# A change to a kernel

A Trainium2 kernel in raw Bass. Each change is traced through the code before it is run; then its result is given, and at the end why.

## The inputs

From the reference program:

~~~python
D_MODEL = 1024
BATCH = 1
SEQ = 1024
DEPTH = 1
ATTN_HEADS = 8
ATTN_KV_GROUPS = 2
HEAD_DIM = 64
IDX_HEADS = 4
IDX_DIM = 64
TOPK_MAX = 256
Q_BLOCK = 128
NUM_BUCKETS = 32
MAX_DISTANCE = 128
HGRN_HEADS = 4
HGRN_DIM = 128
HGRN_CHUNK = 64
CONV_W = 512
CONV_K = 3
D_FF = 4 * D_MODEL
ATTN_W = ATTN_HEADS * HEAD_DIM
KV_W = ATTN_KV_GROUPS * HEAD_DIM
HGRN_W = HGRN_HEADS * HGRN_DIM
N_BRANCH = 3
EPS = 1e-6
SPLITS = (ATTN_W, KV_W, KV_W,
          IDX_HEADS * IDX_DIM, IDX_DIM, IDX_HEADS,
          HGRN_W, HGRN_W, HGRN_W, HGRN_W,
          CONV_W, CONV_W, CONV_W,
          N_BRANCH * D_MODEL)
D_IN_PROJ = sum(SPLITS)
MLA_HEADS = 4
QK_NOPE_DIM = 128
QK_ROPE_DIM = 64
QK_DIM = QK_NOPE_DIM + QK_ROPE_DIM
V_HEAD_DIM = 128
Q_LORA_RANK = 512
KV_LORA_RANK = 256
MLA_WIDTH = MLA_HEADS * V_HEAD_DIM
ROPE_THETA = 10000.0
POOL_WINDOWS = (2, 4, 8, 16)
POOL_GROUPS = len(POOL_WINDOWS)
POOL_WIDTH = D_MODEL - MLA_WIDTH
POOL_GROUP_DIM = POOL_WIDTH // POOL_GROUPS
def setup_inputs(seed=0):
    out = dict(first_inputs(seed))
    for name, value in second_inputs(seed + 1).items():
        if name != "x":
            out[name + "_2"] = value
    return out
def setup_inputs(seed=0):
    import zlib
    import numpy as np
    out = dict(_drawn_inputs(seed))
    spreads = {}
    factors = {'q_norm_g': 8.0,
     'k_norm_g': 8.0,
     'hgrn_norm_g': 8.0,
     'ln_mlp_g': 3.107,
     'q_norm_g_2': 8.0,
     'kv_norm_g_2': 8.0,
     'ln_b_2': 2.87}
    for name, (base, spread) in spreads.items():
        noise = np.random.default_rng([zlib.crc32(name.encode()), seed]).standard_normal(out[name].shape)
        drawn = base * np.exp(spread * noise) if base else spread * noise
        out[name] = __import__('jax').numpy.asarray(drawn.astype(out[name].dtype))
    for name, factor in factors.items():
        out[name] = (out[name] * factor).astype(out[name].dtype)
    return out
~~~

## The kernel

This version passes the check below. Parts that the changes do not touch are left out, as marked.

~~~python
from contextlib import ExitStack
import numpy as np
import concourse.bass as bass
from concourse import mybir
F32 = mybir.dt.float32
F32R = mybir.dt.float32r
I32 = mybir.dt.int32
ACT = mybir.ActivationFunctionType
ALU = mybir.AluOpType
AX = mybir.AxisListType
P = 128
S = 1024
D = 1024
NT = D // P
NB = S // P
# ... lines 16 to 21 left out
HG_HEADS = 4
LEVELS = 7
CONV_T = 4
# ... lines 25 to 33 left out
N_QK, N_CONV, N_HG, N_GATE = 9, 12, 16, 24
# ... lines 35 to 43 left out
FIRST = {}
# ... lines 45 to 58 left out
def shape_constants():
# ... lines 60 to 94 left out
    masks = np.zeros((P, LEVELS + 1, P), np.int32)
    for lv in range(LEVELS):
        m = 64 >> lv
        same = (i[:, None] // (2 * m)) == (i[None, :] // (2 * m))
        masks[:, lv, :] = same & ((i[:, None] // m) % 2 == 0) & ((i[None, :] // m) % 2 == 1)
    masks[:, LEVELS, :] = np.eye(P, dtype=np.int32)
# ... lines 101 to 103 left out
for _name, _w in (("ln_mix", 8), ("ln_mlp", 8), ("hg_norm", 1), ("q_norm", 1), ("k_norm", 1), ("conv", 12),
                  ("pool_scale", 4), ("q_norm_2", 4), ("kv_norm_2", 2), ("ln_g", 8), ("ln_b", 8)):
    SMALL[_name] = (_c, _w)
    _c += _w
N_SMALL = _c
def attention_uses(st, heads):
    uses, n = [("qk", st, 0)], NB * heads
    for i in range(n + 3):
        uses += [("qk", st, i + 1)] * (i + 1 < n)
# ... lines 113 to 123 stand in the diff
def misc_plan():
    uses = [("stat", "x"), "iwT"]
    uses += [("idx", b, h) for b in range(2, NB) for h in range(IDX_HEADS)]
    uses += ["vT"] + [("bias", h) for h in range(HEADS)]
    uses += [key for key in GATE_PHASE if key[0] != "G"]
    uses += attention_uses(0, HEADS)
    uses += ["ss1"]
    uses += [("pool", g) for g in range(4)]
    uses += [("stat", "xq"), ("stat", "xkv"), ("swap", 0), ("swap", 1), ("swap", 2)]
    uses += [("v2T", h) for h in range(MLA_HEADS)]
    uses += attention_uses(1, MLA_HEADS)
    uses += ["mu", ("stat", "var")]
    plan, ready, free = {}, [0, 0], [0, 0]
    for m, key in enumerate(uses):
        s = m % 2
        ready[s] += not (isinstance(key, tuple) and key[0] == "stat")
# ... lines 140 to 142 left out
STATS = [("x", NT)] + [(("qk", j), 1) for j in range(5)] + [(("hg", h), 1) for h in range(HG_HEADS)]
STATS += [("xq", 4), ("xkv", 2), ("var", NT)]
STAT_BASE, STAT_NO = {}, {}
_c = 0
for _i, (_k, _w) in enumerate(STATS):
    STAT_BASE[_k], STAT_NO[_k] = _c, _i
    _c += _w
def build(nc, t):
    with ExitStack() as ctx:
        BASE = 16512
        MISC = misc_plan()
        def sem(name):
            return ctx.enter_context(nc.semaphore(name))
        def at(name, kb, shape, dt=F32):
            return nc.alloc_sbuf_tensor_at(name, shape, dt, offset=BASE + int(kb * 1024))
# ... lines 158 to 165 left out
        V1 = at("V1", 152, [P, NB, P])
# ... lines 167 to 171 left out
        iw = at("iw", 195, [P, NB, IDX_HEADS])
# ... lines 173 to 175 left out
        hmask = at("hmask", 195.5, [P, LEVELS + 1, P], I32)
        rstd = at("rstd", 199.5, [P, S])
        assert 184 * 1024 + N_CST * 4 <= 194.5 * 1024 and N_SMALL * 4 <= 512
        hq = at("hq", 88, [P, 4, S])
        hG = at("hG", 104, [P, S])
        hk = at("hk", 108, [P, S])
        hE = at("hE", 112, [P, 2, S])
        hW = at("hW", 120, [P, 2, S])
        hattn = at("hattn", 128, [P, NB, P])
        hiT = at("hiT", 132, [P, NB, P])
        hkT = at("hkT", 136, [P, NB, P])
# ... lines 187 to 192 stand in the diff
        ysp = at("ysp", 24, [P, 12, 2, S], F32R)
        gates = at("gates", 120, [P, 2, 3, S])
        prod = at("prod", 144, [P, 2, S])
        mixed = at("mixed", 152, [P, NT, S])
        xB = at("xB", 88, [P, NT, S])
        tmpn = at("tmpn", 158, [P, 2, S])
# ... lines 199 to 213 left out
        V2 = at("V2", 40, [P, NB, HALF])
# ... lines 215 to 227 left out
        proj = nc.dram_tensor("proj", (N_CONV + N_HG + N_GATE, P, S), F32, kind="Internal").ap()
        ydram = nc.dram_tensor("ydram", (8, P, S), F32, kind="Internal").ap()
        att_dram = nc.dram_tensor("att_dram", (P, 5 * S), F32, kind="Internal").ap()
        pen_dram = nc.dram_tensor("pen_dram", (P, 4608), F32, kind="Internal").ap()
        skew = nc.dram_tensor("skew", (HEADS, P, 384), F32, kind="Internal")
# ... lines 233 to 238 left out
        unit_out = [sem("unit_out0"), sem("unit_out1")]
        ready = [sem("ready0"), sem("ready1")]
        free = [sem("free0"), sem("free1")]
        spilled = [sem(f"spilled{i}") for i in range(4)]
        squares = sem("squares")
        squares_used = sem("squares_used")
        rstd_ok = sem("rstd_ok")
# ... lines 246 to 257 left out
        toep_in = sem("toep_in")
        parked = sem("parked")
        att_in = sem("att_in")
        pen_in = sem("pen_in")
        gate_ok = sem("gate_ok")
        ss_sq = sem("ss_sq")
# ... lines 264 to 271 stand in the diff
        hk_ok = sem("hk_ok")
        expo = sem("expo")
        decay = sem("decay")
        weighted = sem("weighted")
        hfin = sem("hfin")
        l_ok = sem("l_ok")
# ... lines 278 to 301 left out
        def SM(name, j=0):
            a = SMALL[name][0]
            return small[:, a + j:a + j + 1]
        EPSV = C("rope")[:, 1:2]
        LNEPSV = C("rope")[:, 2:3]
        def mpair(key):
            return pair[2 + MISC[key][0]]
        def wait_ready(eng, key):
            s, r, _ = MISC[key]
            eng.wait_ge(ready[s], r)
        def wait_done(eng, key):
            s, _, f = MISC[key]
            eng.wait_ge(free[s], f + 1)
# ... lines 315 to 320 left out
        def F(key):
            return free[MISC[key][0]]
# ... lines 323 to 334 left out
        def _(sp):
            def load_units(name, first, count, kt):
                src = t[name]
                def body(n, par, hn, rel):
                    if isinstance(n, int) and n < 2:
                        pass
                    else:
                        sp.wait_ge(w_split, n - 1)
                    row = src[rel, :, :] if isinstance(rel, int) else \
                        src[bass.ds(rel, 1), :, :].rearrange("a p n -> p (a n)")
                    sp.dma_start(raw[:, par, 0:kt * P], row).then_inc(w_in[par], 16)
                units(sp, first, count, 2, body)
            sp.dma_start(cst[:, :], t["cst"]).then_inc(consts_in, 16)
            sp.dma_start(small[:, :], t["small"]).then_inc(consts_in, 16)
            sp.dma_start(rb[:, :], t["rel_bias"]).then_inc(consts_in, 16)
            sp.dma_start(hmask[:, :, :].rearrange("p a b -> p (a b)"), t["masks"]).then_inc(consts_in, 16)
            for j in range(NT):
                sp.dma_start(X0[:, j, :], t["xT"][j * P:(j + 1) * P, :]).then_inc(x_in[0], 16)
# ... lines 353 to 359 stand in the diff
                src = bass.AP(skew, h * P * 384 + 127, [[383, P], [1, 256]])
                sp.dma_start(toep[:, h, :], src).then_inc(toep_in, 16)
            for k in range(8):
                if k >= 2:
                    sp.wait_ge(lo_ok, NT + 4 + k - 1)
                sp.dma_start(sq[:, k % 2, :], ydram[k]).then_inc(yin_in[k % 2], 16)
            load_units("w_up", FIRST["up"], N_UP, 4)
            sp.wait_ge(mixed_ok, NT)
            for j in range(NT):
                sp.dma_start(xB[:, j, :], t["xT"][j * P:(j + 1) * P, :]).then_inc(x_in[1], 16)
# ... lines 370 to 375 left out
            for k in range(NT):
                sp.wait_ge(fin_ok, k + 1)
                sp.dma_start(t["outT"][k * P:(k + 1) * P, :], fin[:, k % 2, :]).then_inc(fin_out[k % 2], 16)
            for k in range(2):
                sp.wait_ge(fin_out[k], 16 * (NT // 2))
        @block.gpsimd
        def _(pool):
            def split_units(first, count, kt):
                def body(n, par, hn, rel):
# ... lines 385 to 391 left out
                    nc.gpsimd.tensor_tensor(w_lo[:, par, 0:w], raw[:, par, 0:w],
                                            w_hi[:, par, 0:w].bitcast(F32), ALU.subtract).then_inc(w_split, 1)
# ... lines 394 to 403 left out
        def _(pe):
# ... lines 405 to 434 left out
            def stat(key, name, srcs_n):
                base = STAT_BASE[key]
                wait_room(pe, stat_key(key))
                for k in range(srcs_n):
                    c = base + k
                    pe.wait_ge(squares, c + 1)
# ... lines 441 to 461 left out
            for b in range(2, NB):
                for h in range(IDX_HEADS):
# ... lines 464 to 467 left out
                    for c0 in range(0, P * (b + 1), HALF):
                        c1 = min(c0 + HALF, P * (b + 1))
                        mm = nc.tensor.matmul(mpair(key)[:, c0:c1],
# ... lines 471 to 476 left out
            transposes("vT", lambda c: att[:, 8, c * P:(c + 1) * P], NB)
            for h in range(HEADS):
                key = ("bias", h)
                wait_room(pe, key)
                nc.tensor.matmul(mpair(key)[:, 0:384], rb[:, h:h + 1].broadcast_to([BUCKETS, P]),
                                 C("bucket", BUCKETS), start=True, stop=True).then_inc(R(key), 1)
            products(N_QK, N_CONV + N_HG, 8, hA, lA, 4)
            n = N_IN - N_GATE
            for key in GATE_PHASE:
                h = key[1] if len(key) > 1 else None
                if key[0] == "G":
                    product(n, n % 2, n // 2, 8, hA, lA)
                    n += 1
                elif key[:2] == ("stat", "qk"):
                    stat(("qk", key[2]), "mean64", 1)
# ... lines 492 to 498 stand in the diff
                    if lv < LEVELS:
                        pe.wait_ge(weighted, h * (LEVELS + 1) + lv + 1)
                        ks, qs = hW[:, lv % 2, :], hW[:, lv % 2, :]
                    else:
                        pe.wait_ge(hk_ok, h + 1)
                        ks, qs = hk[:, :], hq[:, 0, :]
                    wait_room(pe, key)
                    for c in range(NB):
                        cc = slice(c * P, (c + 1) * P)
                        mm = nc.tensor.matmul(mpair(key)[:, cc], ks[:, cc], qs[:, cc], start=True, stop=True)
                    mm.then_inc(R(key), 1)
                elif key[0] == "kT":
                    pe.wait_ge(weighted, (h + 1) * (LEVELS + 1))
                    transposes(key, lambda c: hW[:, 1, c * P:(c + 1) * P], NB)
                elif key[0] == "dS":
                    wait_done(pe, ("kT", h))
                    wait_done(pe, ("iT", h))
                    wait_room(pe, key)
                    for c in range(NB - 1):
                        mm = nc.tensor.matmul(mpair(key)[:, c * P:(c + 1) * P], hkT[:, c, :], hiT[:, c, :],
                                              start=True, stop=True)
                    mm.then_inc(R(key), 1)
                elif key[0] == "o":
                    wait_done(pe, ("dS", h))
                    wait_done(pe, ("lv", h, LEVELS))
                    wait_done(pe, ("lv", h, LEVELS - 1))
                    pe.wait_ge(hfin, h + 1)
# ... lines 526 to 533 left out
            def attention(st, heads, dv, buf, logits, values, i0, b0):
                N = NB * heads
                def qk(i):
                    key = ("qk", st, i)
                    wait_room(pe, key)
                    logits(i // heads, i % heads, mpair(key)).then_inc(R(key), 1)
# ... lines 540 to 645 left out
            for r in range(3):
                key = ("swap", r)
                src = qr[:, r, :] if r < 2 else kr[:, :]
# ... lines 649 to 681 left out
        def _(act):
            steps = [0]
            def step(ins):
                steps[0] += 1
                ins.then_inc(act_step, 1)
                act.wait_ge(act_step, steps[0])
            def stat(key, srcs, room, eps=EPSV, src_ok=None):
                base = STAT_BASE[key]
                mk = stat_key(key)
                for k, src in enumerate(srcs):
# ... lines 692 to 696 left out
                    nc.scalar.activation(sq[:, c % 2, :], src, ACT.Square).then_inc(squares, 1)
                act.wait_ge(squares_used, base + len(srcs))
                root(mk, room, eps)
            def root(mk, room, eps):
                if room:
                    act.wait_ge(*room)
                nc.scalar.activation(rstd[:, :], mpair(mk)[:, :], ACT.Ln, bias=eps).then_inc(F(mk), 1)
                wait_done(act, mk)
                nc.scalar.activation(rstd[:, :], rstd[:, :], ACT.Exp, scale=-0.5).then_inc(rstd_ok, 1)
# ... lines 706 to 714 left out
            def read_unit(n, par, hn, dst, func):
                act.wait_ge(unit_mm, n + 1)
                nc.scalar.activation(dst, pair[par][:, :], func).then_inc(unit_out[par], 1)
            for n in range(N_QK):
# ... lines 719 to 724 left out
                if n == 2:
                    c = 0
                    for b in range(2, NB):
                        for h in range(IDX_HEADS):
# ... lines 729 to 732 left out
                            nc.scalar.activation(sq[:, c % 2, 0:w], mpair(("idx", b, h))[:, 0:w], ACT.Relu) \
                              .then_inc(F(("idx", b, h)), 1)
                            c += 1
            wait_ready(act, "vT")
            nc.scalar.copy(V1[:, :, :].rearrange("p a b -> p (a b)"), mpair("vT")[:, :]).then_inc(F("vT"), 1)
            act.wait_ge(idx_used, 6 * IDX_HEADS)
            for h in range(HEADS):
# ... lines 740 to 743 left out
                nc.scalar.mul(sq[:, h % 2, 0:384], mpair(key)[:, 0:384], float(HD) ** 0.5).then_inc(F(key), 1)
                wait_done(act, key)
                act.dma_start(skew.ap()[h], sq[:, h % 2, 0:384]).then_inc(skew_out, 16)
            def spill(first, quads, funcs, peel):
                def quad(i, q):
                    for s in range(4):
                        n = first + s
                        a = i * 4 + n
                        rel = i * 4 + (n - N_QK)
                        if q != 0:
                            act.wait_ge(spilled[s], (i + (first - N_QK) // 4) * 16)
# ... lines 755 to 757 left out
                        dst = proj[rel, :, :] if isinstance(rel, int) else \
                            proj[bass.ds(rel, 1), :, :].rearrange("a p n -> p (a n)")
                        act.dma_start(dst, stage[:, s, :]).then_inc(spilled[s], 16)
                if peel:
                    quad(0, 0)
                with act.Fori(int(peel), quads) as i:
                    quad(i, None)
# ... lines 765 to 781 stand in the diff
                if key[0] == "G":
                    s = (n - N_QK) % 4
                    act.wait_ge(spilled[s], 16 * ((n - N_QK) // 4))
                    read_unit(n, n % 2, n // 2, stage[:, s, :], ACT.Copy)
                    act.wait_ge(unit_out[n % 2], n // 2 + 1)
                    act.dma_start(proj[n - N_QK], stage[:, s, :]).then_inc(spilled[s], 16)
                    n += 1
                    gates_read += 1
                    if gates_read == 2:
                        act.wait_ge(rstd_used, 5)
                        act.dma_start(att_dram, att[:, 3:8, :].rearrange("p a b -> p (a b)")) \
                           .then_inc(parked, 16)
                        act.dma_start(pen_dram, pen[:, :]).then_inc(parked, 16)
                        for s in range(4):
# ... lines 796 to 806 stand in the diff
                elif key[0] == "stat":
                    h = key[2]
# ... lines 809 to 831 stand in the diff
                elif key[0] == "kT":
# ... lines 833 to 838 stand in the diff
                N = NB * heads
                for i in range(N + 1):
                    if i < N:
                        w = n_keys(st, i // heads)
                        act.wait_ge(nm_ok, i0 + i + 1)
                        if i >= 2:
                            act.wait_ge(pT_ps, i0 + i - 1)
                        nc.scalar.activation(buf["Pm"][:, i % 2, 0:w], buf["L"][:, i % 2, 0:w], ACT.Exp,
                                             bias=tiny[:, 12 + i % 4:13 + i % 4],
# ... lines 848 to 855 left out
            for b in (NB - 2, NB - 1):
# ... lines 857 to 897 left out
            def high_x(n, par, hn, rel):
                act.wait_ge(unit_out[par], hn + 1)
                dst, src = tile(actA, rel, 0), tile(xB, rel)
                nc.scalar.copy(dst, src).then_inc(hi_ok, 1)
# ... lines 902 to 930 left out
            for h in range(MLA_HEADS):
# ... lines 932 to 935 left out
                nc.scalar.copy(V2[:, :, h * P:(h + 1) * P],
                               mpair(key)[:, :].rearrange("p (a b) -> p a b", b=P)).then_inc(F(key), 1)
# ... lines 938 to 944 left out
        def _(dve):
            steps = [0]
            def step(ins):
                steps[0] += 1
                ins.then_inc(dve_step, 1)
                dve.wait_ge(dve_step, steps[0])
            V = nc.vector
            def low(c, dst, src, hi):
                dve.wait_ge(hi_ok, c + 1)
                V.tensor_tensor(dst, src, hi.bitcast(F32), ALU.subtract).then_inc(lo_ok, 1)
            def norm_split(c0, q0, tiles, gains, tmp, dst):
                for k in range(len(tiles) + 1):
                    if k < len(tiles):
                        if k >= 2:
                            dve.wait_ge(lo_ok, c0 + k - 1)
                        V.scalar_tensor_tensor(tmp[:, k % 2, :], tiles[k], gains[k], rstd[:, :],
                                               ALU.mult, ALU.mult).then_inc(nrm, 1)
# ... lines 962 to 966 left out
            dve.wait_ge(rstd_ok, 1)
            norm_split(0, 0, [X0[:, j, :] for j in range(NT)], [SM("ln_mix", j) for j in range(NT)], tmpn, actA)
            wait_ready(dve, "iwT")
            V.tensor_scalar(iw[:, :, :], mpair("iwT")[:, :].rearrange("p (a b) -> p a b", b=P)[:, :, 64:68],
                            float(IDX_HEADS) ** -0.5 * float(HD) ** -0.5, None, ALU.mult).then_inc(F("iwT"), 1)
# ... lines 972 to 974 left out
            for b in range(2, NB):
                w = P * (b + 1)
                sc = pen[:, off(b):off(b) + w]
                for h in range(IDX_HEADS):
                    wait_done(dve, ("idx", b, h))
                    src = sq[:, c % 2, 0:w]
                    if h == 0:
                        V.tensor_scalar(sc, src, iw[:, b, h:h + 1], None, ALU.mult).then_inc(idx_used, 1)
# ... lines 983 to 988 left out
                step(V.tensor_tensor(sc[:, w - P:w], sc[:, w - P:w], C("causal"), ALU.add))
# ... lines 990 to 993 left out
            for b in range(2, NB):
# ... lines 995 to 1002 left out
                V.tensor_scalar(sc, sc, 2 * FILL, NEG, ALU.is_gt, ALU.mult).then_inc(pen_ok, 1)
            for j in range(5):
                dve.wait_ge(rstd_ok, 2 + j)
                g = SM("q_norm") if j < 4 else SM("k_norm")
                if j == 0:
                    dve.wait_ge(unit_out[0], 5)
                V.scalar_tensor_tensor(att[:, 3 + j, :], att[:, 3 + j, :], g, rstd[:, :],
# ... lines 1010 to 1051 stand in the diff
                                            ALU.min, ALU.subtract))
                dve.wait_ge(hk_raw, h + 1)
# ... lines 1054 to 1064 stand in the diff
                    V.tensor_tensor(wv[:, :, 1, :], v(hq[:, 0, :])[:, :, 1, :], ev[:, :, 1, :], ALU.mult)
                    V.tensor_tensor(wv[:, :, 0, :], v(hk[:, :])[:, :, 0, :], ev[:, :, 0, :],
                                    ALU.mult).then_inc(weighted, 1)
# ... lines 1068 to 1083 stand in the diff
                for c in range(1, NB - 1):
                    ins = V.scalar_tensor_tensor(hS[:, c + 1, :], hS[:, c, :], tiny[:, c:c + 1],
                                                 dS[:, c * P:(c + 1) * P], ALU.mult, ALU.add)
                    if c < NB - 2:
# ... lines 1088 to 1101 stand in the diff
                    if i < N:
                        b, h = i // heads, i % heads
                        w, key = n_keys(st, b), ("qk", st, i)
                        m = mask(b, h)
                        wait_ready(dve, key)
                        if i >= 2:
                            dve.wait_ge(p_ok, i0 + i - 1)
                        V.tensor_tensor_reduce(buf["L"][:, i % 2, 0:w], mpair(key)[:, 0:w], m, scale, -3.0e38,
                                               ALU.add, ALU.max, tiny[:, 8 + i % 4:9 + i % 4]) \
                         .then_inc(F(key), 1)
                        wait_done(dve, key)
                        V.tensor_scalar(tiny[:, 12 + i % 4:13 + i % 4], tiny[:, 8 + i % 4:9 + i % 4], -1.0,
                                        None, ALU.mult).then_inc(nm_ok, 1)
                    if 2 <= i < N + 2:
# ... lines 1116 to 1118 left out
                        step(V.reciprocal(tiny[:, 20 + j % 4:21 + j % 4], tiny[:, 16 + j % 4:17 + j % 4]))
# ... lines 1120 to 1122 left out
                        a = (j % 2) * HALF
                        V.tensor_scalar(buf["O"][:, b % 2, h * dv:(h + 1) * dv], pair[1][:, a:a + dv],
                                        tiny[:, 20 + j % 4:21 + j % 4], None, ALU.mult).then_inc(o_ok, 1)
                    if i >= 4 and (i - 3) % heads == 0:
                        b = (i - 3) // heads - 1
                        key = ("yT", st, b)
                        wait_ready(dve, key)
                        src = mpair(key)[:, 0:HALF].rearrange("p (a b) -> p a b", b=P)
                        write(b, src).then_inc(F(key), 1)
            dve.wait_ge(pen_in, 16)
            attention(0, HEADS, HD, float(HD) ** -0.5, at1, 0, 0,
                      lambda b, h: pen[:, off(b):off(b) + P * (b + 1)],
                      lambda b, src: V.tensor_copy(yT[:, :, b * P:(b + 1) * P], src))
            for b in (NB - 2, NB - 1):
                wait_done(dve, ("yT", 0, b))
            for k in range(12):
                low(NT + k, ysp[:, k, 1, :], yT[:, k, :] if k < 4 else sq[:, k % 2, :], ysp[:, k, 0, :])
            first = FIRST["up"]
            with dve.Fori(0, 4) as i:
                for jj in range(2):
                    mx = mixed[:, bass.ds(i * 2 + jj, 1), :].rearrange("p a n -> p (a n)")
                    for br in range(3):
                        n = first + 3 * jj + br
# ... lines 1146 to 1149 left out
                        dst = mx if br == 0 else prod[:, br - 1, :]
                        V.tensor_tensor(dst, pair[par][:, :], gates[:, jj, br, :], ALU.mult) \
                         .then_inc(unit_out[par], 1)
                        dve.wait_ge(unit_out[par], hn + 1)
                        if br == 1:
                            V.tensor_tensor(mx, mx, prod[:, 0, :], ALU.add).then_inc(mix_step, 1)
                        if br == 2:
                            dve.wait_ge(mix_step, i * 2 + (jj + 1))
                            V.tensor_tensor(mx, mx, prod[:, 1, :], ALU.add).then_inc(mixed_ok, 1)
# ... lines 1159 to 1163 left out
            def add_x(n, par, hn, rel):
                dve.wait_ge(unit_mm, n + 1)
                x = tile(xB, rel)
                V.tensor_tensor(x, pair[par][:, :], x, ALU.add).then_inc(unit_out[par], 1)
            V.memset(prod[:, 1, :], 0.0).then_inc(ss_sum, 1)
            def add_x_square(n, par, hn, rel):
# ... lines 1170 to 1172 left out
                V.tensor_tensor(prod[:, 0, :], x, x, ALU.mult).then_inc(ss_sq, 1)
                dve.wait_ge(ss_sq, rel + 1)
                dve.wait_ge(ss_sum, rel + 1)
                V.tensor_tensor(prod[:, 1, :], prod[:, 1, :], prod[:, 0, :], ALU.add).then_inc(ss_sum, 1)
# ... lines 1177 to 1180 left out
            dve.wait_ge(rstd_ok, 11)
# ... lines 1182 to 1185 left out
            for g in range(N_GROUP):
# ... lines 1187 to 1189 left out
                def split_u(n, par, hn, rel):
                    c = n - (FIRST["mlp"] + 8 * g)
                    dve.wait_ge(relu_ok, c + 1)
                    V.tensor_copy(tile(uB, rel, 0), mt[:, par, :]).then_inc(hfin, 1)
                    dve.wait_ge(hfin, c + (HG_HEADS + 1))
                    V.tensor_tensor(tile(uB, rel, 1), mt[:, par, :], tile(uB, rel, 0).bitcast(F32),
                                    ALU.subtract).then_inc(u_ok, 1)
# ... lines 1197 to 1199 left out
                else:
                    def add_split(n, par, hn, rel):
# ... lines 1202 to 1204 left out
                        V.tensor_tensor(tile(actA, rel, 1), tile(xB, rel), tile(actA, rel, 0).bitcast(F32),
                                        ALU.subtract).then_inc(lo_ok, 1)
                    units(dve, n0 + 8, 8, 2, add_split)
            base += NT
            for g, win in enumerate(POOL_WINDOWS):
# ... lines 1210 to 1213 left out
                src = u2[:, g, :]
                for d in range(g + 1):
                    sh = 1 << d
                    dst = sq[:, d % 2, :]
                    step(V.tensor_copy(dst[:, 0:sh], src[:, 0:sh]))
                    step(V.tensor_tensor(dst[:, sh:S], src[:, sh:S], src[:, 0:S - sh], ALU.add))
                    src = dst
# ... lines 1221 to 1225 left out
                V.tensor_tensor(u2[:, g, 0:16], other, u2[:, g, 0:16], ALU.subtract).then_inc(pooled_ok, 1)
            for g in range(4):
# ... lines 1228 to 1231 left out
                V.scalar_tensor_tensor(gb[:, g, :], mpair(key)[:, :], SM("pool_scale", g), gb[:, g, :],
                                       ALU.mult, ALU.mult).then_inc(F(key), 1)
            dve.wait_ge(rstd_ok, 12)
# ... lines 1235 to 1238 left out
            dve.wait_ge(rstd_ok, 13)
# ... lines 1240 to 1260 left out
            for r in range(3):
# ... lines 1262 to 1264 left out
                V.tensor_tensor(rtmp[:, :], mpair(key)[:, :], cs[:, 1, :], ALU.mult).then_inc(F(key), 1)
                wait_done(dve, key)
                step(V.tensor_tensor(x, x, cs[:, 0, :], ALU.mult))
                V.tensor_tensor(x, x, rtmp[:, :], ALU.add).then_inc(roped, 1)
                dve.wait_ge(roped, r + 1)
            made = [0]
            def mask2(b, h):
                if h == 0:
                    made[0] += 1
                    V.tensor_scalar(pen2[:, b % 2, :], posb[:, :], posqf[:, b:b + 1], NEG,
                                    ALU.is_gt, ALU.mult).then_inc(pen2_ok, 1)
# ... lines 1276 to 1284 left out
            for j in range(NT):
                src = u2[:, j, :] if j < 4 else gb[:, j - 4, :]
                low(base + j, actA[:, 1, j, :], src, actA[:, 0, j, :])
            def add_scaled(n, par, hn, rel):
# ... lines 1289 to 1295 left out
                else:
                    dve.wait_ge(mu_sum, rel)
                    V.tensor_tensor(mu[:, :], mu[:, :], x, ALU.add).then_inc(mu_sum, 1)
# ... lines 1299 to 1304 left out
            V.tensor_copy(mu[:, :], mpair("mu")[:, :]).then_inc(F("mu"), 1)
            wait_done(dve, "mu")
            for j in range(NT):
                ins = V.tensor_tensor(xB[:, j, :], xB[:, j, :], mu[:, :], ALU.subtract)
                ins.then_inc(centred, 1)
            dve.wait_ge(centred, NT)
            dve.wait_ge(rstd_ok, 14)
            for j in range(NT):
# ... lines 1313 to 1316 left out
                V.tensor_scalar(fin[:, j % 2, :], xB[:, j, :], SM("ln_b", j), None, ALU.add).then_inc(fin_ok, 1)
# ... lines 1318 to 1333 left out
def kernel(**inputs):
# ... lines 1335 to 1339 left out
    aq, ak, av, iq, ik, iw, hq, hf, hi, hg, cb, cc, ch, gt = (w[:, cut[i]:cut[i + 1]] for i in range(14))
# ... lines 1341 to 1386 left out
~~~

## The check

Each version is built for the chip and then run in the instruction-level simulator with its race detector on. The run must end, and the outputs must be finite and agree with the reference within bounds. A version can fail by a data race, a semaphore race, a deadlock, NaN or inf, wrong values, a read of memory that it has not written, or a refusal by the build. The simulator fills memory that was never written with NaN and refuses most reads of bytes that still belong to an earlier tile.

## Change 1, to the kernel above

~~~diff
--- before.py
+++ after.py
@@ -113,11 +113,12 @@
         uses += [("yT", st, (i - 2) // heads - 1)] * (i >= 3 and (i - 2) % heads == 0)
     return uses
 def gate_phase():
-    order = [("G",)] + [("stat", "qk", j) for j in range(5)] + [("G",)] * 7
+    order = [("G",)] + [("stat", "qk", j) for j in range(5)] + [("G",)] * 6 + [("iT", 0)]
     for h in range(HG_HEADS):
-        order += [("iT", h), ("lv", h, 0), ("lv", h, 1), ("G",), ("lv", h, 2), ("lv", h, 3), ("G",)]
+        order += [("lv", h, 0), ("lv", h, 1), ("G",), ("lv", h, 2), ("lv", h, 3), ("G",)]
         order += [("lv", h, 4), ("lv", h, 5), ("G",), ("lv", h, 6), ("lv", h, 7), ("kT", h), ("G",)]
-        order += [("dS", h), ("o", h), ("stat", "hg", h)]
+        order += [("dS", h), ("o", h)] + [("iT", h + 1)] * (h + 1 < HG_HEADS) + [("stat", "hg", h)]
+    order += [("G",)]
     assert order.count(("G",)) == N_GATE
     return order
 GATE_PHASE = gate_phase()
@@ -187,6 +188,9 @@
         hS = at("hS", 140, [P, NB, P])
         hqG = at("hqG", 144, [P, S])
         hy = at("hy", 148, [P, S])
+        cin = at("cin", 88, [P, 3 * CONV_T, S])
+        cu = at("cu", 136, [P, S])
+        cy = at("cy", 140, [P, 2, S])
         at1 = dict(L=at("a_L", 24, [P, 2, S]), Pm=at("a_P", 32, [P, 2, S]), PT=at("a_PT", 40, [P, 2, S]),
                    O=at("a_O", 48, [P, 2, HALF]))
         yT = at("yT", 158, [P, 4, S])
@@ -264,8 +268,11 @@
         ss_sum = sem("ss_sum")
         mu_sum = sem("mu_sum")
         mix_step = sem("mix_step")
-        head_in = sem("head_in")
-        y_out = sem("y_out")
+        conv_in = [sem(f"conv_in{i}") for i in range(CONV_T)]
+        zi_in = sem("zi_in")
+        q_in = sem("q_in")
+        g_in = sem("g_in")
+        y_out = [sem("y_out0"), sem("y_out1")]
         y_made = sem("y_made")
         lsg = sem("lsg")
         hk_raw = sem("hk_raw")
@@ -353,7 +360,8 @@
             load_units("w_in", 0, N_IN, 8)
             sp.wait_ge(skew_out, 16 * HEADS)
             sp.wait_ge(y_made, CONV_T + HG_HEADS)
-            sp.wait_ge(y_out, 16 * (CONV_T + HG_HEADS))
+            for par in range(2):
+                sp.wait_ge(y_out[par], 16 * ((CONV_T + HG_HEADS) // 2))
             sp.dma_start(att[:, 3:8, :].rearrange("p a b -> p (a b)"), att_dram).then_inc(att_in, 16)
             sp.dma_start(pen[:, :], pen_dram).then_inc(pen_in, 16)
             for h in range(HEADS):
@@ -492,7 +500,7 @@
                 elif key[0] == "stat":
                     stat(("hg", key[2]), "mean128", 1)
                 elif key[0] == "iT":
-                    pe.wait_ge(head_in, 16 * (CONV_T + h + 1))
+                    pe.wait_ge(zi_in, 16 * (h + 1))
                     transposes(key, lambda c: hq[:, 2, c * P:(c + 1) * P], NB)
                 elif key[0] == "lv":
                     lv = key[2]
@@ -765,17 +773,26 @@
             spill(N_QK, N_CONV // 4, [ACT.Copy] * 4, True)
             spill(N_QK + N_CONV, N_HG // 4, [ACT.Copy] * 3 + [ACT.Silu], False)
             act.wait_ge(skew_out, 16 * HEADS)
-            def load_tiles(j):
-                if j < CONV_T:
-                    src, dst = proj[3 * j:3 * j + 3], hq[:, 0:3, :]
-                else:
-                    a = N_CONV + 4 * (j - CONV_T)
-                    src, dst = proj[a:a + 4], hq[:, :, :]
-                act.dma_start(dst, src.rearrange("a p n -> p a n")).then_inc(head_in, 16)
+            def load_head(h, first, count, landed):
+                a = N_CONV + 4 * h + first
+                act.dma_start(hq[:, first:first + count, :], proj[a:a + count].rearrange("a p n -> p a n")) \
+                   .then_inc(landed, 16)
             def store_y(j):
                 act.wait_ge(y_made, j + 1)
-                k = 4 + j if j < CONV_T else j - CONV_T
-                act.dma_start(ydram[k], hy[:, :]).then_inc(y_out, 16)
+                if j < CONV_T:
+                    act.dma_start(ydram[4 + j], cy[:, j % 2, :]).then_inc(y_out[j % 2], 16)
+                else:
+                    act.dma_start(ydram[j - CONV_T], hy[:, :]).then_inc(y_out[j % 2], 16)
+            def before_levels(h):
+                act.wait_ge(zi_in, 16 * (h + 1))
+                step(nc.scalar.activation(hE[:, 1, :], hq[:, 1, :], ACT.Abs))
+                step(nc.scalar.activation(hE[:, 1, :], hE[:, 1, :], ACT.Exp, scale=-1.0))
+                nc.scalar.activation(hE[:, 1, :], hE[:, 1, :], ACT.Ln, bias=1.0).then_inc(lsg, 1)
+                act.wait_ge(hk_raw, h + 1)
+                nc.scalar.activation(hk[:, :], hk[:, :], ACT.Exp, scale=-1.0).then_inc(hk_ok, 1)
+                for lv in range(2):
+                    act.wait_ge(expo, h * (LEVELS + 1) + lv + 1)
+                    nc.scalar.activation(hE[:, lv % 2, :], hE[:, lv % 2, :], ACT.Exp).then_inc(decay, 1)
             n, quads, gates_read = N_IN - N_GATE, (N_CONV + N_HG) // 4, 0
             for key in GATE_PHASE:
                 h = key[1] if len(key) > 1 else None
@@ -796,11 +813,18 @@
                             act.wait_ge(spilled[s], 16 * quads)
                     if gates_read == 3:
                         act.wait_ge(parked, 32)
-                        load_tiles(0)
-                    if 4 <= gates_read <= 8:
-                        store_y(gates_read - 4) if gates_read < 8 else None
-                        if gates_read < 8:
-                            load_tiles(gates_read - 3)
+                        for j in range(CONV_T):
+                            act.dma_start(cin[:, 3 * j:3 * j + 3, :],
+                                          proj[3 * j:3 * j + 3].rearrange("a p n -> p a n")).then_inc(conv_in[j], 16)
+                    if gates_read in (4, 5, 6):
+                        store_y(gates_read - 4)
+                    if gates_read == 5:
+                        load_head(0, 1, 2, zi_in)
+                        load_head(0, 0, 1, q_in)
+                        load_head(0, 3, 1, g_in)
+                    if gates_read == 7:
+                        store_y(CONV_T - 1)
+                        before_levels(0)
                 elif key[:2] == ("stat", "qk"):
                     j = key[2]
                     stat(("qk", j), [att[:, 3 + j, :]], (rstd_used, j) if j else None)
@@ -809,23 +833,26 @@
                     stat(("hg", h), [mpair(("o", h))[:, :]], (rstd_used, 5) if h == 0 else (y_made, CONV_T + h))
                     store_y(CONV_T + h)
                     if h < HG_HEADS - 1:
-                        load_tiles(CONV_T + h + 1)
+                        load_head(h + 1, 3, 1, g_in)
                 elif key[0] == "iT":
-                    act.wait_ge(head_in, 16 * (CONV_T + h + 1))
-                    step(nc.scalar.activation(hE[:, 1, :], hq[:, 1, :], ACT.Abs))
-                    step(nc.scalar.activation(hE[:, 1, :], hE[:, 1, :], ACT.Exp, scale=-1.0))
-                    nc.scalar.activation(hE[:, 1, :], hE[:, 1, :], ACT.Ln, bias=1.0).then_inc(lsg, 1)
                     wait_ready(act, key)
+                    if h:
+                        wait_ready(act, ("o", h - 1))
                     nc.scalar.copy(hiT[:, :, :].rearrange("p a b -> p (a b)"), mpair(key)[:, :]) \
                       .then_inc(F(key), 1)
-                    act.wait_ge(hk_raw, h + 1)
-                    nc.scalar.activation(hk[:, :], hk[:, :], ACT.Exp, scale=-1.0).then_inc(hk_ok, 1)
                 elif key[0] == "lv":
                     lv = key[2]
-                    if lv < LEVELS:
+                    if lv == 2 and h < HG_HEADS - 1:
+                        act.wait_ge(expo, h * (LEVELS + 1) + 1)
+                        wait_ready(act, ("iT", h))
+                        load_head(h + 1, 1, 2, zi_in)
+                    if 2 <= lv < LEVELS:
                         act.wait_ge(expo, h * (LEVELS + 1) + lv + 1)
                         nc.scalar.activation(hE[:, lv % 2, :], hE[:, lv % 2, :], ACT.Exp).then_inc(decay, 1)
-                    else:
+                    elif lv == LEVELS:
+                        if h == 0:
+                            for par in range(2):
+                                act.wait_ge(y_out[par], 16 * (CONV_T // 2))
                         nc.scalar.activation(hqG[:, :], hG[:, :], ACT.Exp).then_inc(decay, 1)
                         act.wait_ge(expo, (h + 1) * (LEVELS + 1))
                         nc.scalar.activation(hE[:, 1, :], hE[:, 1, :], ACT.Exp).then_inc(decay, 1)
@@ -833,6 +860,11 @@
                     wait_ready(act, key)
                     nc.scalar.copy(hkT[:, :, :].rearrange("p a b -> p (a b)"), mpair(key)[:, :]) \
                       .then_inc(F(key), 1)
+                    if h < HG_HEADS - 1:
+                        act.wait_ge(hfin, h + 1)
+                        wait_ready(act, ("lv", h, LEVELS))
+                        load_head(h + 1, 0, 1, q_in)
+                        before_levels(h + 1)
                 elif key[0] == "o":
                     wait_ready(act, key)
             def attention(st, heads, buf, i0):
@@ -1010,42 +1042,43 @@
                                        ALU.mult, ALU.mult).then_inc(rstd_used, 1)
             dve.wait_ge(pen_ok, 9)
             dve.wait_ge(parked, 32)
+            for j in range(CONV_T):
+                dve.wait_ge(conv_in[j], 16)
+                y = cy[:, j % 2, :]
+                step(V.tensor_tensor(cu[:, :], cin[:, 3 * j, :], cin[:, 3 * j + 1, :], ALU.mult))
+                if j >= 2:
+                    dve.wait_ge(y_out[j % 2], 16 * (j // 2))
+                step(V.tensor_scalar(y, cu[:, :], SM("conv", 2 * 4 + j), None, ALU.mult))
+                for d in (1, 2):
+                    step(V.scalar_tensor_tensor(y[:, d:S], cu[:, 0:S - d], SM("conv", (2 - d) * 4 + j),
+                                                y[:, d:S], ALU.mult, ALU.add))
+                V.tensor_tensor(y, y, cin[:, 3 * j + 2, :], ALU.mult).then_inc(y_made, 1)
+                dve.wait_ge(y_made, j + 1)
             step(V.memset(hattn[:, :, :], 0.0))
-            for j in range(CONV_T):
-                dve.wait_ge(head_in, 16 * (j + 1))
-                step(V.tensor_tensor(hG[:, :], hq[:, 0, :], hq[:, 1, :], ALU.mult))
-                step(V.tensor_scalar(hk[:, :], hG[:, :], SM("conv", 2 * 4 + j), None, ALU.mult))
-                for d in (1, 2):
-                    step(V.scalar_tensor_tensor(hk[:, d:S], hG[:, 0:S - d], SM("conv", (2 - d) * 4 + j),
-                                                hk[:, d:S], ALU.mult, ALU.add))
-                if j:
-                    dve.wait_ge(y_out, 16 * j)
-                V.tensor_tensor(hy[:, :], hk[:, :], hq[:, 2, :], ALU.mult).then_inc(y_made, 1)
-            for h in range(HG_HEADS):
-                e0 = h * (LEVELS + 1)
-                def exponents(lv):
-                    dst = hE[:, lv % 2, :]
-                    if lv < LEVELS:
-                        m = 64 >> lv
-                        gv = hG[:, :].rearrange("p (n x m) -> p n x m", x=2, m=m)
-                        dv = dst.rearrange("p (n x m) -> p n x m", x=2, m=m)
-                        mid = gv[:, :, 0, m - 1:m].broadcast_to([P, S // (2 * m), m])
-                        V.tensor_tensor(dv[:, :, 1, :], gv[:, :, 1, :], mid, ALU.subtract)
-                        V.tensor_tensor(dv[:, :, 0, :], mid, gv[:, :, 0, :], ALU.subtract).then_inc(expo, 1)
-                    else:
-                        gv = hG[:, :].rearrange("p (n m) -> p n m", m=P)
-                        V.tensor_tensor(dst.rearrange("p (n m) -> p n m", m=P),
-                                        gv[:, :, P - 1:P].broadcast_to([P, NB, P]), gv,
-                                        ALU.subtract).then_inc(expo, 1)
-                def keep(lv):
-                    key = ("lv", h, lv)
-                    wait_ready(dve, key)
-                    if lv:
-                        wait_done(dve, ("lv", h, lv - 1))
-                    V.copy_predicated(hattn[:, :, :],
-                                      hmask[:, lv:lv + 1, :].broadcast_to([P, NB, P]),
-                                      mpair(key)[:, :].rearrange("p (a b) -> p a b", b=P)).then_inc(F(key), 1)
+            def exponents(lv):
+                dst = hE[:, lv % 2, :]
+                if lv < LEVELS:
+                    m = 64 >> lv
+                    gv = hG[:, :].rearrange("p (n x m) -> p n x m", x=2, m=m)
+                    dv = dst.rearrange("p (n x m) -> p n x m", x=2, m=m)
+                    mid = gv[:, :, 0, m - 1:m].broadcast_to([P, S // (2 * m), m])
+                    V.tensor_tensor(dv[:, :, 1, :], gv[:, :, 1, :], mid, ALU.subtract)
+                    V.tensor_tensor(dv[:, :, 0, :], mid, gv[:, :, 0, :], ALU.subtract).then_inc(expo, 1)
+                else:
+                    gv = hG[:, :].rearrange("p (n m) -> p n m", m=P)
+                    V.tensor_tensor(dst.rearrange("p (n m) -> p n m", m=P),
+                                    gv[:, :, P - 1:P].broadcast_to([P, NB, P]), gv,
+                                    ALU.subtract).then_inc(expo, 1)
+            def keep(h, lv):
+                key = ("lv", h, lv)
+                wait_ready(dve, key)
+                if lv:
+                    wait_done(dve, ("lv", h, lv - 1))
+                V.copy_predicated(hattn[:, :, :], hmask[:, lv:lv + 1, :].broadcast_to([P, NB, P]),
+                                  mpair(key)[:, :].rearrange("p (a b) -> p a b", b=P)).then_inc(F(key), 1)
+            def before_levels(h):
                 dve.wait_ge(lsg, h + 1)
+                dve.wait_ge(zi_in, 16 * (h + 1))
                 V.scalar_tensor_tensor(hk[:, :], hq[:, 1, :], 0.0, hE[:, 1, :], ALU.max, ALU.add) \
                  .then_inc(hk_raw, 1)
                 step(V.scalar_tensor_tensor(hE[:, 0, :], hq[:, 1, :], 0.0, hE[:, 1, :],
@@ -1054,11 +1087,30 @@
                 step(V.tensor_tensor_scan(hG[:, :], C("reset"), hE[:, 0, :], 0.0, ALU.mult, ALU.add))
                 exponents(0)
                 exponents(1)
+            def finish(h):
+                key = ("o", h)
+                wait_ready(dve, key)
+                dve.wait_ge(squares, STAT_BASE[("hg", h)] + 1)
+                if h:
+                    j = CONV_T + h - 1
+                    dve.wait_ge(y_out[j % 2], 16 * (j // 2 + 1))
+                dve.wait_ge(g_in, 16 * (h + 1))
+                V.scalar_tensor_tensor(hy[:, :], mpair(key)[:, :], SM("hg_norm"), hq[:, 3, :],
+                                       ALU.mult, ALU.mult).then_inc(F(key), 1)
+                wait_done(dve, key)
+                dve.wait_ge(rstd_ok, 7 + h)
+                V.tensor_tensor(hy[:, :], hy[:, :], rstd[:, :], ALU.mult).then_inc(y_made, 1)
+            before_levels(0)
+            for h in range(HG_HEADS):
+                e0 = h * (LEVELS + 1)
                 dve.wait_ge(hk_ok, h + 1)
+                dve.wait_ge(q_in, 16 * (h + 1))
                 for lv in range(LEVELS):
                     dve.wait_ge(decay, h * (LEVELS + 2) + lv + 1)
                     if lv >= 2:
                         wait_ready(dve, ("lv", h, lv - 2))
+                    elif h:
+                        wait_ready(dve, ("lv", h - 1, LEVELS - 1) if lv == 0 else ("kT", h - 1))
                     m = 64 >> lv
                     v = lambda a: a.rearrange("p (n x m) -> p n x m", x=2, m=m)
                     wv, ev = v(hW[:, lv % 2, :]), v(hE[:, lv % 2, :])
@@ -1068,16 +1120,21 @@
                     if lv + 2 <= LEVELS:
                         dve.wait_ge(weighted, e0 + lv + 1)
                         exponents(lv + 2)
+                    if lv == 1 and h:
+                        finish(h - 1)
                     if lv >= 1:
-                        keep(lv - 1)
+                        keep(h, lv - 1)
                 dve.wait_ge(decay, h * (LEVELS + 2) + LEVELS + 1)
                 step(V.tensor_copy(tiny[:, 0:8], hqG[:, P - 1:S:P]))
                 V.tensor_tensor(hqG[:, :], hqG[:, :], hq[:, 0, :], ALU.mult).then_inc(hfin, 1)
                 dve.wait_ge(decay, (h + 1) * (LEVELS + 2))
                 wait_ready(dve, ("lv", h, LEVELS - 2))
                 V.tensor_tensor(hW[:, 1, :], hk[:, :], hE[:, 1, :], ALU.mult).then_inc(weighted, 1)
-                keep(LEVELS - 1)
-                keep(LEVELS)
+                keep(h, LEVELS - 1)
+                keep(h, LEVELS)
+                if h + 1 < HG_HEADS:
+                    dve.wait_ge(weighted, e0 + LEVELS + 1)
+                    before_levels(h + 1)
                 wait_ready(dve, ("dS", h))
                 dS = mpair(("dS", h))
                 step(V.tensor_copy(hS[:, 1, :], dS[:, 0:P]))
@@ -1088,14 +1145,7 @@
                         step(ins)
                     else:
                         ins.then_inc(F(("dS", h)), 1)
-                wait_ready(dve, ("o", h))
-                dve.wait_ge(squares, STAT_BASE[("hg", h)] + 1)
-                dve.wait_ge(y_out, 16 * (CONV_T + h))
-                V.scalar_tensor_tensor(hy[:, :], mpair(("o", h))[:, :], SM("hg_norm"), hq[:, 3, :],
-                                       ALU.mult, ALU.mult).then_inc(F(("o", h)), 1)
-                wait_done(dve, ("o", h))
-                dve.wait_ge(rstd_ok, 7 + h)
-                V.tensor_tensor(hy[:, :], hy[:, :], rstd[:, :], ALU.mult).then_inc(y_made, 1)
+            finish(HG_HEADS - 1)
             def attention(st, heads, dv, scale, buf, i0, b0, mask, write):
                 N = NB * heads
                 for i in range(N + 4):
~~~

### Trace

1. Hunks in order.
- `gate_phase`: ("iT",0) comes before the last of the first eight G's. ("iT",h+1) follows ("o",h), before its stat. One G goes to the end.
- Buffers: `cin` kb 88-136, `cu` 136-140, `cy` 140-148.
- Semaphores: `head_in` becomes `conv_in[4]`, `zi_in`, `q_in`, `g_in`; `y_out` becomes a pair.
- SP: waits for both `y_out`.
- PE: iT waits on `zi_in`.
- Activation: `load_head`, `store_y`, `before_levels`, and new load points.
- Vector: conv from `cin`, `before_levels`, `finish` delayed, new waits in the level loop.

2. G count. Before: 1+7+4*4 = 24. After: 1+6+16+1 = 24, so the assert holds. `misc_plan` takes the non-G keys in order and PE follows GATE_PHASE. Activation walks the same list, with gates_read 7 at the G before iT 0.

3. Misc slots alternate m%2. Per head the old order had iT, lv0..7, kT, dS, o, stat = 13 keys. The new order has the same 13, with iT(h+1) between o(h) and stat(h). Let iT0 = parity a. Then lv0 = a+1, lv7 = a+8, kT = a+9, dS = a+10, o = a+11, iT1 = a+12, stat0 = a+13, lv0(1) = a+14. Each allocation needs the key two before to be freed: stat0 needs o0 freed, and lv0(1) needs iT1 freed.

4. Is there a deadlock at stat(h)? PE at stat0 does `wait_room`, which needs o0 freed. o0 is freed by `finish(0)` on Vector, which runs at head 1, lv==1, before `keep(1,0)`. Vector reaches it after `decay` for lv 0 and 1 of head 1. Those come from Activation's `before_levels(1)`, issued at kT(0), before o(0). Vector at head 1 lv 0 waits `hk_ok` 2, `q_in` 32, decay 11, and for h also `wait_ready(("lv",0,6))`; at lv 1 it waits kT 0 ready. None of these needs stat0. `finish(0)` waits o0 ready, squares of hg 0, `g_in` 16, and then `rstd_ok` 7 after freeing o0.

5. Squares are made by Activation in `stat`, reading `mpair(("o",0))`. Activation order is kT0, o0 (wait_ready), iT1, stat0. At iT1 it waits ready(iT1): PE's `wait_room` for iT1 = a+12 needs dS0 = a+10 freed, which Vector does at c = 6 of head 0. PE also waits `zi_in` 32, loaded at lv==2 of head 0. Activation then does Square, PE stat0 waits room, Vector's `finish(0)` frees o0, PE makes the mean, and Activation's root raises `rstd_ok` to 7. Here `finish(0)` frees o before waiting `rstd_ok`, so the chain closes.

6. Activation's root in stat0 has room (y_made, CONV_T+h) = 4 for h = 1 (rstd_used 5 for h = 0). For h = 1, y_made 5 means finish(0)'s last multiply, so rstd is free. Then `store_y(4+h)` waits y_made 5+h, raised by finish(h). Vector has no need of Activation beyond rstd_ok there. Next, Activation's lv 2 of head 1 waits expo 8+3 = 11. Vector raises it at head 1 lv 0 (exponents(2)), which comes before finish.

7. expo counts. Head h: exponents 0..7 give 8h+1..8h+8. For head 1, exponents 0,1 are issued in `before_levels(1)` on Vector after `weighted` 8: counts 9, 10. Activation's before_levels waits h*8+lv+1 = 9, 10. Decay per head: lv 0..6 is 7, hqG 8, level-7 exp 9 = LEVELS+2. Vector waits h*9+lv+1, h*9+8, (h+1)*9. On Activation, lv==7 issues hqG (8) then the level-7 exp (9), in FIFO order on one engine.

8. Activation's before_levels(1) writes hE[:,1] with Abs. The last reader of hE[:,1] in head 0 is Vector's `hW[:,1] = hk*hE[:,1]`, which raises `weighted` 8. Is Activation ordered behind it? At kT0 it does `wait_ready(kT0)`; PE's kT waits `weighted` 8 and is then ready. Closed. hE[:,0] is written by Vector's before_levels(1); its last reader is weighted lv 6, on Vector, and `dve.wait_ge(weighted, e0+8)` covers it.

9. hk. Vector's before_levels(1) writes hk. Readers in head 0: PE level 7 (`ks = hk`), where keep(0,7) waited ready lv7, and Vector's own weights, covered by `weighted` 8. Closed. hG: Vector rewrites it in head 1. Activation's read for hqG is closed by decay 8, waited earlier.

10. hq loads for head 1. `load_head(1,1,2)` at lv==2 of head 0 writes hq 1 and 2. Readers of hq[:,1] are Activation's Abs (steps), Vector's hk_raw, and Vector's step on hE[:,0]; expo 1 follows them. hq 2 is read by PE's iT(0): `wait_ready`. Closed. `load_head(1,0,1)` at kT0: hq 0 is read by Vector's weights (kT ready implies weighted 8), by the hfin multiply, and by PE's lv7 (`qs = hq[:,0]`); waits on hfin 1 and lv7 ready are printed. hq 3 load at stat(h) comes after store_y, which waits y_made 5+h; finish(h)'s read precedes it. Closed.

11. The semaphores `zi_in`, `q_in`, `g_in` have one load in flight? zi_in for head 1 is issued after iT(0) was ready, and so after zi_in 16 landed. q_in for head 2 is issued after hfin 2, which follows q_in 32. g_in likewise. The waits by PE, Vector and Activation are exact multiples.

12. Head 0 loads at gates_read 5: hq kb 88-104 overlays cin 88-136, which holds tiles 0-11. hq 0-3 overlays cin tiles 0..3, read by conv j=0 (tiles 0-2) and j=1 (tile 3 in its first op). store_y(1) at gates_read 5 waits y_made 2. Closed. hG (104) is cin tile 4, hk tile 5, hE 6-7, hW 8-9, hattn 10, hiT 11 (132-136). Activation's before_levels(0) writes hE after store_y(3), y_made 4. The hattn memset follows `y_made` 4 on Vector. hiT is written by Activation at iT0, after store_y(3). hkT 136 is cu, dead. hS 140 and hqG 144 overlay cy 140-148, hy is 148. store of cy[0] is kb 140-144 and cy[1] 144-148.

13. Do hqG and hS overwrite cy under a DMA? Activation waits y_out[par] 32 at lv==7, h==0, before hqG. hS is written by Vector after ready(dS0), and after decay 8, which follows. Closed. hS slot 0 is unprinted; its initialisation may be absent or unread.

14. y_out shares: y_out[par] for j even 0,2. Store 0 and 2: Vector before y of j=2 waits y_out[0] 16, and store 2 follows y_made 3, so no two are in flight. Then j=4 (head 0) goes on y_out[0]: issued after the 32 waits. j=5 on y_out[1]: finish(1) waits j=4: y_out[0] ≥ 48. finish(2): j=5, y_out[1] 16*3 = 48. finish(3): j=6, y_out[0] 64. Totals: 4 each = 64, and SP waits 16*4. hy is single: store 5 issued after finish(1), fine.

15. cin load safety. All of kb 88-136 is written at gates_read 3. What lived there earlier? The old first load wrote 88-100 only, with hG, hk written by Vector after `head_in`. Now the DMA writes 100-136 when Activation has passed parked 32. V1 is at 152, tmpn at 158. att and pen addresses are unprinted; `att[:,3:8]` and pen are parked into att_dram and pen_dram before, so the overlay with hq..hy is intended. Which other readers could touch 100-136? att[:,3:8] holds 5 tiles, 20 KB, and pen 4608*4 = 18 KB: 38 KB in all. Vector formerly waited parked 32 before its own writes to hG, hk and hattn, and pen_ok 9, which covers Vector's own work. Parked 32 covers the DMA reads; rstd_used 5 is waited before parking. The pen park must follow pen_ok; the printed line waits only rstd_used 5, a later Vector instruction than the pen writes, unless completion is out of order, and Vector's queue is strict FIFO. Old writers of 88-104 and of 104-148 had the same last-use gates, apart from what lies beneath in kb 100-136, whose lines are left out. X0's address is unprinted too; its reads by norm_split finished before the first product ended, through lo_ok.

16. PE's last old readers: att tile 8 by the vT transposes (wait_ready vT on Activation), and products use hA, lA, whose addresses must lie outside hq..hy since G matmuls continue throughout the phase. The index matmuls read att tiles too; Activation waited their results.

17. hW under PE at the head boundary. Head 1 lv 0 writes hW[:,0], last read by PE lv 6 of head 0: `wait_ready(lv, h-1, 6)`. lv 1 writes hW[:,1], last read by kT transposes: waited. hW[:,1] and lv 5 are covered. hiT: Activation's copy at iT(1) overwrites it; PE's dS0 and o0 read it, and `wait_ready(("o", h-1))` closes that. hkT: copied at kT1, its reader dS0 long done. hattn: keep(1,0) with the mask overwrites it, while PE o(0) reads hattn; finish(0) waits ready(o0) just before keep. Closed. hqG: Activation's write at lv7 of head 1 against PE o(0)'s read: o ready was waited. `tiny[:, 0:8]` likewise is Vector only.

18. The new trap: Vector's before_levels(1) sits before `wait_ready(dS 0)`. It waits lsg 2, which Activation raises after kT0's copy and hfin 1 and lv7 ready. PE's kT room needs lv 6 freed by keep(6), already issued. zi_in 32 is loaded at lv 2. Then hk_raw, and Activation's hk_ok, then expo. No wait of Activation there needs dS. Its kT copy frees kT for PE's dS. No cycle.

19. iT0 on PE: room needs stat qk 3 freed. Activation's iT0 comes after before_levels(0), which waits hk_raw 1 and expo 1,2 from Vector's before_levels(0), run before the level loop. PE at G number 8, after iT0, needs pair space from Activation; Activation reads iT0 first, then that G. PE lv0 needs stat qk 4 freed. Vector's conv waits directly on nothing that PE raises. Vector lv 2 waits decay 3, which Activation raises at key lv 2 after passing G; the G unit needs PE, and PE passed lv 1, which needs weighted 2. PE lv 2 needs lv 0 freed: keep(0) on Vector at lv==1. Closed. For head 1, PE's lv 0 comes after stat0, which needs finish(0); keep(1,0) comes after finish. PE's wait_room for lv 1 needs stat0 freed by Activation's Ln; fine.

20. Activation's before_levels(1) writes hE[:,1] by Exp for lv 1 after expo 10; Vector's scan intermediates are stepped. `wait_ready(act, ("iT",h))` at lv 2 is satisfied. The final G comes after stat(3), and the code past it uses the same semaphore totals. finish(3) on Vector waits o(3), g_in 64, y_out[0] 64. squares for hg 3 is raised by Activation without need of finish. Within GATE_PHASE buffer sq is used only by stats. Loads of proj tiles: conv tiles 0-11, heads at 12+4h, spills waited at gates_read 2.

21. Semaphore count: removed 2, added 9 (conv_in four, zi, q, g, y_out two), net +7. The total is not printed in full.

22. Forecast: every changed hazard closes by a printed wait. The riskiest access is the cin load over kb 88-136, whose neighbours are partly unprinted; `act.wait_ge(parked, 32)` closes what is shown. Second is hiT's early overwrite, closed by `wait_ready(act, ("o", h - 1))`. The forecast is a pass.

Verdict before the run: it passes the check (chance of passing: 80 in 100).

### Result

The version failed with a data race.

~~~text
RaceCondition: Single-core race (core 0)
WRITE(yT_87) without proper synchronization with prior op READ(stage_59) that updates spilled3 to 208, but this WRITE only waited on spilled3 >= 192. The prior op is SDMA packets on HWDGE queue of Activation (qActDynamicHW) engines 0,1,2,3,4,5,6,7,8,9,10,11,12,13,14,15 (#86 on engine 0).
Prior Instruction I-8804 : ACT DMACopy wait:S[unit_out0]>=31 out=[dt.float32@proj_set+6684672:[[1024, 128], [1, 1024]]] in=[dt.float32@stage_59_set+3072:[[4096, 128], [1, 1024]]] queue=qActDynamicHW mode=Copy oob_is_err=True cce_op=AluOpType.bypass single_packet=False ant_dge_precooked=True  update:S[spilled3]+=16
Current Instruction I-11319 : DVE TensorCopy wait:S[ready0]>=49 out=[dt.float32@yT_87_set:[[4096, 128], [1024, 4], [1, 128]]] in=[dt.float32@pair2_set:[[1024, 128], [1, 512]]]  update:S[free0]++1
~~~

## Trying a fix

I-8804 is Activation's store of the last G tile from `stage` slot 3: tile 51, the 13th store there, so `spilled3` reaches 208. I-11319 is Vector's `yT` copy over those bytes, covered only to 192. Before the change that G preceded `store_y(7)`. On each ring the later write to `ydram` followed the earlier `stage` read, so SP's `y_out` waits and `pen_in` protected it. `order += [("G",)]` puts it after `store_y(7)`, outside that chain. Slots 0 to 2 store last before `store_y(7)`. The repair must order store 208 before the first `yT` write. SP's wait also holds back the `toep` and other loads.

~~~diff
--- before.py
+++ after.py
@@ -363,4 +363,5 @@
             for par in range(2):
                 sp.wait_ge(y_out[par], 16 * ((CONV_T + HG_HEADS) // 2))
+            sp.wait_ge(spilled[3], 16 * ((N_CONV + N_HG + N_GATE) // 4))
             sp.dma_start(att[:, 3:8, :].rearrange("p a b -> p (a b)"), att_dram).then_inc(att_in, 16)
             sp.dma_start(pen[:, :], pen_dram).then_inc(pen_in, 16)
~~~

The wait is 16 * (52 // 4) = 208, the final count of the phase. SP then issues the `pen` load, and Vector waits `pen_in` before any `yT` write, so the read is ordered. No cycle arises: SP has already issued every `w_in` load, and Activation's last G needs none of SP's later loads. No space or semaphore is added. The remaining risk is a later access in left-out lines that relied on the old order. Chance of passing: 86 in 100.

The patched version passed the check.

The pass confirms that SP's wait for 208 orders the last `stage` read before `yT`; the patched version was not run on a chip. It is a cure, and keeps every part of the change. It gives up an overlap: the `att`, `pen`, `toep` and `ydram` loads now wait for the last G's store.

## Why change 1 failed

The rule that decides the case: within one ring, a later packet's write comes after an earlier packet's read. Both DMAs span 128 partitions, so by the Trainium skill's DMA page each uses 16 engines, and `store_y(7)` had a write behind the spill's read on every ring. SP's wait for all of `y_out`, then `pen_in`, carried that order to Vector before attention.

Once the store is issued after `store_y(7)`, no wait on `y_out` covers its read. Its own full count would, since by the same page the full count means that all the data has landed; so would the full count of a later DMA with packets on all the same rings. The failing version waited for neither before `yT`. The chip has the same unordered pair. A corrupted gate tile needs a very late DMA, and that was not run.

The trace in hindsight. Step 20 went wrong: "The final G comes after stat(3), and the code past it uses the same semaphore totals." Equal totals were taken as equal protection. The step did not ask which later wait covers the moved DMA's read of `stage`. Step 14 counted `y_out` to 64 on each parity without noticing that it had also vouched for earlier spills on that queue. Following Activation's last G forward to the next writes over `stage` would have raised the question. The address of `stage` is in left-out lines; that `yT = at("yT", 158, ...)` lies over it comes from the message. Step 22's claim that every changed hazard closes by a printed wait is false for the same reason.

Step 6 misstates the room for h = 1: `(y_made, CONV_T + h)` is 5, not 4. Step 4 gives decay 11 for head 1; level 0 waits 10 and level 1 waits 11.

To carry over. When a DMA is moved behind another on the same HWDGE queue, list the waits on the other's semaphore that had also covered the moved one, and find another wait that covers it before its source buffer is reused by a compute engine or by another queue: one for its own full count, or one for the full count of a later DMA whose packets follow its reads on every ring it uses.
